# A change to a kernel

A Trainium2 kernel in raw Bass. Each change is traced through the code before it is run; then its result is given, and at the end why.

## The inputs

From the reference program:

~~~python
D_MODEL = 1024
BATCH = 1
SEQ = 256
DEPTH = 1
MIX_WIDTH = D_MODEL
MOBA_HEAD_DIM = 64
MOBA_WIDTH = MIX_WIDTH // 2
MOBA_HEADS = MOBA_WIDTH // MOBA_HEAD_DIM
MOBA_BLOCK = 256
MOBA_TOPK = 3
MOBA_Q_CHUNK = 64
GDN_HEAD_DIM = 128
GDN_WIDTH = MIX_WIDTH - MOBA_WIDTH
GDN_HEADS = GDN_WIDTH // GDN_HEAD_DIM
GDN_CONV = 4
GDN_CHUNK = 64
N_GROUPS = 4
EXPERTS_PER_GROUP = 8
EXPERT_TOPK = 2
EXPERT_FF = D_MODEL // 4
RMS_EPS = 1e-6
IN_SPLITS = (MOBA_WIDTH, MOBA_WIDTH, MOBA_WIDTH, 3 * GDN_WIDTH, GDN_WIDTH, GDN_HEADS, GDN_HEADS)
IN_PROJ_WIDTH = 3 * MOBA_WIDTH + 4 * GDN_WIDTH + 2 * GDN_HEADS
GRID_W = 64
CTX_LEN = 256
HEAD_DIM = 64
A_HEADS = 8
A_KV_HEADS = 2
A_WINDOW = 128
A_BLOCK = 128
B_HEADS = 8
NA_MAX_KH = 8
NA_KW = 16
NA_ROW_BLOCK = 2
A_WIDTH = A_HEADS * HEAD_DIM
A_KV_WIDTH = A_KV_HEADS * HEAD_DIM
B_WIDTH = B_HEADS * HEAD_DIM
MIX_WIDTH_2 = A_WIDTH + B_WIDTH
IN_COLS = A_WIDTH + 2 * A_KV_WIDTH + 3 * B_WIDTH
N_MOD = 6
ROPE_BASE = 10000.0
EPS = 1e-6
def setup_inputs(seed=0):
    out = dict(first_inputs(seed))
    for name, value in second_inputs(seed + 1).items():
        if name != "x":
            out[name + "_2"] = value
    return out
def setup_inputs(seed=0):
    import zlib
    import numpy as np
    out = dict(_drawn_inputs(seed))
    spreads = {}
    factors = {'gdn_norm': 3.549,
     'final_norm': 2.919,
     'b_mod_2': 3.455,
     'norm1_g_2': 6.725,
     'qn_a_2': 8.0,
     'kn_a_2': 8.0,
     'sink_a_2': 8.0,
     'qn_b_2': 8.0,
     'kn_b_2': 8.0,
     'rpb_b_2': 25.646,
     'on_a_2': 13.955,
     'on_b_2': 19.901,
     'norm2_g_2': 3.933}
    for name, (base, spread) in spreads.items():
        noise = np.random.default_rng([zlib.crc32(name.encode()), seed]).standard_normal(out[name].shape)
        drawn = base * np.exp(spread * noise) if base else spread * noise
        out[name] = __import__('jax').numpy.asarray(drawn.astype(out[name].dtype))
    for name, factor in factors.items():
        out[name] = (out[name] * factor).astype(out[name].dtype)
    return out
~~~

## The kernel

This version passes the check below. Parts that the changes do not touch are left out, as marked.

~~~python
from contextlib import ExitStack
import concourse.bass as bass
import numpy as np
from concourse import mybir
F32 = mybir.dt.float32
F32R = mybir.dt.float32r
I32 = mybir.dt.int32
ALU = mybir.AluOpType
ACT = mybir.ActivationFunctionType
AX = mybir.AxisListType.X
P = 128
T = 256
NB = T // P
D = 1024
KD = D // P
# ... lines 16 to 19 left out
MH, MD = 8, 64
# ... lines 21 to 24 left out
NG, EG, NE, FF = 4, 8, 32, 256
NR = NG + NE
SLOTS = 32
EPG = P // SLOTS
ROUNDS = T // SLOTS
PASSES = NE // EPG
GRID = 64
AH, BH, HD = 8, 8, 64
# ... lines 33 to 36 left out
SLOT = 2048
NS = 8
MU = 12
LEVELS = 7
PAIRS_A = (0, 5, 1, 4, 2, 7, 3, 6)
ROUTE_POWER = 4
# ... lines 43 to 49 stand in the diff
        full = np.zeros((P, a.shape[1]), np.float32)
        full[:a.shape[0]] = a
        at[name] = (sum(c.shape[1] for c in cols), a.shape[1])
# ... lines 53 to 68 left out
    put("slots", np.tile(np.tile(np.arange(SLOTS), EPG)[None], (P, 1)))
# ... lines 70 to 101 left out
def two_blocks(nc, consts, where, i, out):
    with ExitStack() as ctx:
        def sb(name, shape, dt=F32):
            return ctx.enter_context(nc.sbuf_tensor(name, shape, dt))
        def sem(name):
            return ctx.enter_context(nc.semaphore(name))
# ... lines 108 to 112 left out
        xres = sb("residual", [P, NB, D])
        parts, end = {}, 0
        with ExitStack() as place:
            for name, first, shape in (("hidden_parts", 2048, [P, 2, 2, 512]), ("unit_parts0", 8192, [P, 2, SLOT]),
                                       ("unit_parts1", 13824, [P, 2, SLOT]), ("column_parts", 17920, [P, 2, KD, T]),
                                       ("unit_parts2", 22016, [P, 2, SLOT])):
                if first > end:
                    place.enter_context(nc.sbuf_tensor(f"before_{name}", [P, first - end], F32))
# ... lines 121 to 126 left out
        modT = sb("mod_cols", [P, 48, 2])
# ... lines 128 to 135 left out
        def ar(a, *dims):
            n = int(np.prod(dims))
            v = arena[:, a:a + n]
            if len(dims) == 1:
                return v
            names = "abcd"[:len(dims)]
            return v.rearrange(f"p ({' '.join(names)}) -> p {' '.join(names)}", **dict(zip(names[1:], dims[1:])))
# ... lines 143 to 158 left out
        csil = ar(25380, KD, 32)
        rows = ar(25636, P)
# ... lines 161 to 167 stand in the diff
        Ysb = ar(14848, 2, 512)
# ... lines 169 to 180 stand in the diff
        oT, h3T = ar(0, KD, T), ar(0, KD, T)
        hnx = ar(4096, NB, D)
        xgain = ar(8192, NB, D)
# ... lines 184 to 186 left out
        kcaT, kcbT = ar(18688, 1, T), ar(18944, 4, T)
# ... lines 188 to 192 left out
        PSV = [ctx.enter_context(nc.psum_tensor(f"psv{n}", [P, 512], F32)) for n in range(3)]
        PSA = [ctx.enter_context(nc.psum_tensor(f"psa{n}", [P, 512], F32)) for n in range(3)]
        PSX = [ctx.enter_context(nc.psum_tensor(f"psx{n}", [P, 512], F32)) for n in range(2)]
        rpb_pad = nc.dram_tensor("rpb_pad", (BH, 1024), F32, kind="Internal").ap()
        out_sum_ready, out_sum_added = sem("out_sum_ready"), sem("out_sum_added")
        tokens_gained = sem("tokens_gained")
        route_gained, logits_ready = map(sem, ("route_gained", "logits_ready"))
        halves_scaled, parts_squared = sem("halves_scaled"), sem("parts_squared")
        s_ident, s_const, s_gain, s_gate, s_rows, s_small, s_wr = map(sem, ("s_ident", "s_const", "s_gain", "s_gate", "s_rows", "s_small", "s_wr"))
        s_x = [sem(f"s_x{b}") for b in range(NB)]
        s_ctx, s_fin_bc, s_ffn_bc, s_out = map(sem, ("s_ctx", "s_fin_bc", "s_ffn_bc", "s_out"))
        s_pad0, s_pad1, s_pad2, s_bias_rows, bias_done = map(sem, ("s_pad0", "s_pad1", "s_pad2", "s_bias_rows", "bias_done"))
        v_ready, v_free, a_ready, a_free = map(sem, ("v_ready", "v_free", "a_ready", "a_free"))
        mod_ready, mod_copied = sem("mod_ready"), sem("mod_copied")
        power_req, power_done, dve_chain, act_chain = map(sem, ("power_req", "power_done", "dve_chain", "act_chain"))
        moe_unit_used, moe_onehots_picked = sem("moe_unit_used"), sem("moe_onehots_picked")
        ctx_landed, ctx_ready, ctx_copied = map(sem, ("ctx_landed", "ctx_ready", "ctx_copied"))
        ctx_a_landed, ctx_a_ready, ctx_a_copied = map(sem, ("ctx_a_landed", "ctx_a_ready", "ctx_a_copied"))
        unit_landed = [sem(f"unit_landed{n}") for n in range(NS)]
        expert_landed = [sem(f"expert_landed{n}") for n in range(MU)]
        unit2_landed = [sem(f"unit2_landed{n}") for n in range(NS)]
        squares_done, rows_normed, pad_done, silu_done, conv_done, qk_squares_done, qk_normed = map(
            sem, ("squares_done", "rows_normed", "pad_done", "silu_done", "conv_done", "qk_squares_done", "qk_normed"))
        log_decay_done, decay_rows_done, decay_exp_done, decay_arg_done, decay_done, csil_ready, csil_done, softplus_req, softplus_done = map(
            sem, ("log_decay_done", "decay_rows_done", "decay_exp_done", "decay_arg_done", "decay_done", "csil_ready", "csil_done", "softplus_req",
                  "softplus_done"))
        corner_zeroed = sem("corner_zeroed")
        level_masked, moba_values_done, moba_values_copied = map(sem, ("level_masked", "moba_values_done", "moba_values_copied"))
        moba_max_done, moba_exp_done, moba_probs_done, delta_out_done, first_block_done, attention_added = map(
            sem, ("moba_max_done", "moba_exp_done", "moba_probs_done", "delta_out_done", "first_block_done", "attention_added"))
        route_exp_req, route_exp_done, chosen_done, trips_ready = map(
            sem, ("route_exp_req", "route_exp_done", "chosen_done", "trips_ready"))
        moe_onehots_done, moe_tokens_ready, moe_tokens_copied, moe_scatter_ready, moe_scatter_copied, moe_gate_up_done, moe_silu_done, moe_hidden_done, moe_hidden_turned, moe_hidden_copied, moe_down_done, moe_down_copied, moe_sums_ready, moe_sums_added = map(
            sem, ("moe_onehots_done", "moe_tokens_ready", "moe_tokens_copied", "moe_scatter_ready", "moe_scatter_copied", "moe_gate_up_done", "moe_silu_done", "moe_hidden_done", "moe_hidden_turned", "moe_hidden_copied", "moe_down_done",
                  "moe_down_copied", "moe_sums_ready", "moe_sums_added"))
        scores2_done, exps2_done, turned2_done, probs2_copied, heads_squared = map(sem, ("scores2_done", "exps2_done", "turned2_done", "probs2_copied", "heads_squared"))
        upper_done, lower_done, columns_split = map(sem, ("upper_done", "lower_done", "columns_split"))
# ... lines 230 to 261 left out
        trips_i = sb("trips", [P, 2], I32)
# ... lines 263 to 265 left out
        def unit512(lst, w, c0, ncols=512):
            kk = SLOT // ncols
            for k0 in range(0, KD, kk):
                lst.append((ncols, w[k0 * P:(k0 + kk) * P, c0:c0 + ncols].rearrange("(k p) n -> p k n", p=P)))
        w_in = i["w_in"].rearrange("l d n -> (l d) n")
        w_mod = i["w_mod_2"].rearrange("l d n -> (l d) n")
        w_out = i["w_out"].rearrange("l d n -> (l d) n")
        for c0 in (1536, 2048, 2560):
            unit512(pre, w_in, c0)
        pre.append((8, w_in[:, 3584:3592].rearrange("(k p) n -> p k n", p=P)))
        for c0 in (1024, 0, 512, 3072):
# ... lines 277 to 281 left out
        w_in2 = i["w_in_2"].rearrange("l d n -> (l d) n")
# ... lines 283 to 285 left out
        def mod_part(n):
            return (mp if n < MOD_LAST else late_mp)[:, n % 2, :]
        out_banks = (PSA[0], PSA[1], PSA[2], PSX[0])
        def mview(n):
            return ring[:, mslot[n], :] if n < NS else xslot[:, n - NS, :]
# ... lines 291 to 296 stand in the diff
                up_half, pair = divmod(n, 4)
                src = (w_gate, w_up)[up_half][bass.ds(e0, EPG), :, :].rearrange("e (p k) f -> p e (k f)", k=KD)
                sp.dma_start(v, src[:, :, pair * 2 * FF:(pair + 1) * 2 * FF]).then_inc(expert_landed[n], 32)
            else:
                half, fc = divmod(n - KD, 2)
                src = w_down[bass.ds(e0, EPG), fc * P:(fc + 1) * P, half * 512:half * 512 + 512]
                sp.dma_start(v, src.rearrange("e p d -> p e d")).then_inc(expert_landed[n], 32)
        post = []
        w_out2 = i["w_out_2"].rearrange("l d n -> (l d) n")
# ... lines 306 to 315 stand in the diff
        for n in range(FP):
            unit512(post, wg2, n * 256, 256)
            unit512(post, wu2, n * 256, 256)
            post.append((D, wd2[n * 256:(n + 1) * 256, :].rearrange("(k p) n -> p k n", p=P)))
        def slot_view(n, ncols, src):
# ... lines 321 to 340 left out
        at = {}
        freed, freed2 = [], []
        @block.tensor
        def _(pe):
# ... lines 345 to 361 left out
            def unit(k=1):
                nonlocal nu
                got = []
                for _ in range(k):
                    pe.wait_ge(unit_landed[nu % NS], 16 * (nu // NS + 1))
                    ncols, src = pre[nu]
# ... lines 368 to 389 left out
            def keep_busy(bank, n):
                for _ in range(n):
                    pe.matmul(bank[0:32, 0:KD * 32], csil[:, 0, :], csil.rearrange("p k c -> p (k c)"), start=True, stop=True)
# ... lines 393 to 423 left out
            def mod_products(n, units, freed):
                if n == 0:
                    pe.wait_ge(csil_done, 1)
                bank = mod_bank
                if n > 0:
                    pe.wait_ge(mod_copied, n)
                for r in range(2):
                    for j in range(4):
                        k = 4 * r + j
                        mm = pe.matmul(bank[32 * j:32 * j + 32, :], csil[:, k, :], units[r][:, j, :],
                                       start=(r == 0), stop=(r == 1))
                mm.then_inc(mod_ready, 1)
                freed.extend([(mod_ready, n + 1)] * 2)
            def mod_sums(n):
                pe.wait_ge(mod_copied, n + 1)
                bank = v_bank()
                if n in MOD_GATES:
                    pe.matmul(bank[:], c("sumrow"), mod_part(n), start=True, stop=True).then_inc(v_ready, 1)
                else:
                    for cc in range(4):
                        mm = pe.matmul(bank[:, 2 * cc:2 * cc + 2], mod_part(n)[:, cc * P:(cc + 1) * P], c("sum2"),
                                       start=True, stop=True)
                    mm.then_inc(v_ready, 1)
                at["mod", n] = nv
# ... lines 448 to 659 left out
            for kp in range(2):
                turn_pair(xres, kp, v_bank()).then_inc(v_ready, 1)
# ... lines 662 to 667 left out
            for kp in range(2, 4):
                turn_pair(xres, kp, v_bank()).then_inc(v_ready, 1)
            for half in range(2):
                freed.extend([(out_sum_ready, 2 * half + 2)] * 2)
            mXT, mCT, mG, mHT, mY, mSc = PSA[0:2], PSV[0], PSV[1], PSV[2], (PSA[2], PSX[0]), (PSX[1], PSV[0])
            def ctx_a(b, k0, k1):
                for k in range(k0, k1):
                    mm = pe.matmul(mY[b][:, 0:256], hTc[:, k, b * P:(b + 1) * P], cw_ka[:, k, :],
# ... lines 676 to 685 stand in the diff
            turn_pair(hnc, 0, a_bank()).then_inc(a_ready, 1)
            turn_pair(hnc, 1, a_bank()).then_inc(a_ready, 1)
            pe.wait_ge(v_free, nv)
# ... lines 689 to 698 stand in the diff
            pe.matmul(bank[:, 0:NE], c("before"), sel[:, 0, :], start=True, stop=True)
            pe.matmul(bank[:, NE:2 * NE], c("ones"), sel[:, 0, :], start=True, stop=False)
            pe.matmul(bank[:, NE:2 * NE], c("before"), sel[:, 1, :], start=False, stop=True).then_inc(v_ready, 1)
            bank = v_bank()
            pe.matmul(bank[:, 0:NE], c("ones"), sel[:, 0, :], start=True, stop=False)
            pe.matmul(bank[:, 0:NE], c("ones"), sel[:, 1, :], start=False, stop=True).then_inc(v_ready, 1)
            pe.wait_ge(rows_normed, 3)
            def turn_weights(t):
                pe.wait_ge(moe_onehots_done, t + 1)
                for b in range(NB):
                    mm = pe.transpose(mCT[:, b * P:(b + 1) * P], PdC[:, b, :, :].rearrange("p e s -> p (e s)"), ident)
                mm.then_inc(moe_scatter_ready, 1)
            def expert_pass(t, first=False):
                pe.wait_ge(moe_onehots_picked, t + 1)
                if not first:
                    pe.wait_ge(moe_tokens_copied, 2 * t)
                    pe.wait_ge(ctx_copied, t)
                for half in range(2):
                    for kk in range(4):
                        k = 4 * half + kk
                        for b in range(NB):
                            mm = pe.matmul(mXT[half][:, kk * P:(kk + 1) * P], h2[:, b, k * P:(k + 1) * P],
                                           Pd[:, b, :, :].rearrange("p e s -> p (e s)"), start=(b == 0), stop=(b == 1))
                    mm.then_inc(moe_tokens_ready, 1)
                if first:
                    pe.wait_ge(v_free, nv)
                else:
# ... lines 726 to 758 stand in the diff
                for half in range(2):
                    for fc in range(2):
                        n = KD + 2 * half + fc
                        pe.wait_ge(expert_landed[n], 32 * t + 32)
# ... lines 763 to 768 left out
                for half in range(2):
                    pe.wait_ge(moe_down_copied, 2 * t + 1 + half)
# ... lines 771 to 775 left out
            expert_pass(0, first=True)
            pe.wait_ge(trips_ready, 1)
# ... lines 778 to 792 stand in the diff
                at["t", b] = nv, na
            for n, (k, ncols) in enumerate(((1, 256), (2, 512), (2, 512), (2, 512), (2, 512))):
                units = [unit2(nu2 + m) for m in range(k)]
                for b in range(NB):
# ... lines 797 to 800 left out
                    for kk in range(KD):
                        mm = pe.matmul(bank[:, 0:ncols], hTx[:, kk, b * P:(b + 1) * P], units[kk // (KD // k)][:, kk % (KD // k), :],
# ... lines 803 to 810 stand in the diff
                for cp in range(0, len(heads), 2):
                    bank = v_bank()
                    for m, cc in enumerate(heads[cp:cp + 2]):
# ... lines 814 to 819 stand in the diff
            turn_heads(lambda b, cc: cA[:, b, 0:128], [0])
            pe.wait_ge(qk2_normed, 3)
# ... lines 822 to 827 stand in the diff
            turn_heads(lambda b, cc: pB[:, b, cc * P:(cc + 1) * P], [0, 1, 2, 3])
            pe.wait_ge(v_free, nv)
            pe.wait_ge(a_free, na)
            SB = at["SB"] = (PSA[na % 3], PSA[(na + 2) % 3], PSA[(na + 1) % 3], PSV[2])
# ... lines 832 to 871 left out
            def values2(p):
                steps = []
                for n in (2 * p, 2 * p + 1):
# ... lines 875 to 878 left out
                    r0, c0 = HD * (h % 2), P * (h // 2)
# ... lines 880 to 1000 left out
        def _(sp):
# ... lines 1002 to 1004 left out
            def stream(first, end):
                for n in range(first, end):
                    ncols, src = pre[n]
# ... lines 1008 to 1027 left out
            sp.dma_start(head4[:, 0, :], v("A_log").broadcast_to((P, 4))).then_inc(s_small, 16)
            sp.dma_start(head4[:, 1, :], v("dt_bias").broadcast_to((P, 4))).then_inc(s_small, 16)
            for n, name in enumerate(("qn_a_2", "kn_a_2", "qn_b_2", "kn_b_2")):
                sp.dma_start(qkn[:, n, :], v(name).broadcast_to((P, HD))).then_inc(s_small, 16)
            sp.dma_start(sink[:], v("sink_a_2").broadcast_to((P, AH))).then_inc(s_small, 16)
            for which in range(2):
                c0 = (2 + 3 * which) * D
                sp.dma_start(gbc[:, which, :], v("b_mod_2")[:, c0:c0 + D].broadcast_to((P, D))).then_inc(s_gate, 16)
# ... lines 1036 to 1038 left out
            stream(4, early)
            sp.wait_ge(a_ready, at["z"])
            load_expert_unit(sp, 9, 0)
# ... lines 1042 to 1060 stand in the diff
                elif n in (KD + 1, KD + 3):
                    sp.wait_ge(moe_down_done, 2 * t - 1 if n == KD + 1 else 2 * t)
                else:
# ... lines 1064 to 1074 stand in the diff
            with sp.Fori(2, trips) as t:
                sp.reg_mov(first_expert, (t & (PASSES - 1)) * EPG)
                e0 = sp.snap(first_expert, min_val=0, max_val=NE - EPG)
                sp.reg_mov(first_column, (t & (PASSES - 1)) * CTX_W + CTX_C0)
                c0 = sp.snap(first_column, min_val=CTX_C0, max_val=CTX_C0 + (PASSES - 1) * CTX_W)
                for n in range(MU):
                    expert_slot_free(n, t)
# ... lines 1082 to 1093 stand in the diff
                b, half = divmod(m, 2)
                sp.wait_ge(result_done, m + 1)
                sp.dma_start(out[0, b * P:(b + 1) * P, half * 512:half * 512 + 512],
                             xres[:, b, half * 512:half * 512 + 512]).then_inc(s_out, 16)
            sp.wait_ge(s_out, 16 * 2 * NB)
        @block.scalar
        def _(act):
            na = 0
            nch = 0
            def link(ins):
                nonlocal nch
                nch += 1
                ins.then_inc(act_chain, 1)
                act.wait_ge(act_chain, nch)
# ... lines 1108 to 1114 left out
            def squares(src, dst):
                for b in range(NB):
                    act.activation(dst[:, b, :], src[:, b, :], ACT.Square, accum_out=ss[:, b:b + 1]).then_inc(squares_done, 1)
            def turned(dst, scale=None, shift=None, pairs=(1, 3)):
# ... lines 1119 to 1177 left out
            def x_mod(n):
                act.wait_ge(mod_ready, n + 1)
                if n >= 2:
                    act.wait_ge(v_ready, at["mod", n - 2])
                act.activation(mod_part(n), mod_bank[:], ACT.Copy).then_inc(mod_copied, 1)
# ... lines 1183 to 1233 left out
            act.wait_ge(v_ready, at["S"])
            act.dma_start(ffn_bc, v("ffn_norm").broadcast_to((P, D))).then_inc(s_ffn_bc, 16)
            for n in MOD_DELTA[1:]:
                x_mod(n)
            act.wait_ge(v_ready, at["delta"])
            act.dma_start(hnc[:], v("ctx_2").rearrange("a (b p) d -> p (a b) d", p=P)).then_inc(s_ctx, 16)
            act.wait_ge(s_ctx, 16)
# ... lines 1241 to 1248 stand in the diff
            for b in range(NB):
                ins = act.activation(h2[:, b, :], h2[:, b, :], ACT.Copy, scale=rstd[:, b:b + 1])
                if b == 0:
                    turned(hTc, modA[:, 1, :], modT[:, 0:KD, 1], pairs=range(2, KD // 2))
            ins.then_inc(rows_normed, 1)
            def a_out(dsts):
                for dst in dsts:
                    bank = a_take()
                    act.activation(dst, bank[:, 0:dst.shape[1]], ACT.Copy).then_inc(a_free, 1)
            act.wait_ge(s_pad2, 16)
# ... lines 1259 to 1264 stand in the diff
                for half in range(2):
                    act.wait_ge(moe_tokens_ready, 2 * t + 1 + half)
                    act.activation(XT[:, 4 * half:4 * half + 4, :], mXT[half][:].rearrange("p (k s) -> p k s", k=4),
                                   ACT.Copy).then_inc(moe_tokens_copied, 1)
                def weights_out():
                    act.wait_ge(moe_scatter_ready, t + 1)
                    act.activation(CT[:], mCT[:, 0:NB * P], ACT.Copy).then_inc(moe_scatter_copied, 1)
                if not first:
                    act.wait_ge(moe_sums_ready, 4 * t)
                    weights_out()
                    act.wait_ge(moe_hidden_done, t)
# ... lines 1276 to 1284 stand in the diff
                    act.activation(Ysb[:, half, :], mY[half][:], ACT.Copy).then_inc(moe_down_copied, 1)
                for n in range(2 * NB):
                    half, b = divmod(n, NB)
                    act.wait_ge(parts_squared, 4 * t + n + 2)
                    act.wait_ge(moe_sums_added, 4 * t + n + 1)
                    act.activation(xjunk, xres[:, b, half * 512:half * 512 + 512], ACT.Square, accum_out=part_ss[:, n:n + 1])
                    act.wait_ge(halves_scaled, 4 * t + n + 1)
                    act.activation(xgt[:, n % 2, :], xgt[:, n % 2, :], ACT.Square,
                                   accum_out=part_ss[:, 4 + n:5 + n]).then_inc(parts_squared, 1)
            act.sem_inc(parts_squared, 2)
            expert_pass(0, first=True)
            act.wait_ge(trips_ready, 1)
            trips = value_trips(act)
            with act.Fori(1, trips) as t:
                expert_pass(t)
            act.wait_ge(moe_sums_added, 4 * trips)
            def turned_block(dst, b, scale, shift=None):
                bank = a_take()
                for kk in range(4):
                    k = 4 + kk
                    d_, b_ = dst[:, k, b * P:(b + 1) * P], bank[:, kk * P:(kk + 1) * P]
                    if shift is None:
                        ins = act.activation(d_, b_, ACT.Copy, scale=scale[:, k:k + 1])
# ... lines 1308 to 1315 stand in the diff
                for r2 in range(2):
                    for odd in range(2):
                        src = bass.AP(tensor=rpb_pad.tensor, offset=(7 - 2 * b - r2) * GRID + 1024 * odd,
# ... lines 1319 to 1321 left out
                        act.dma_start(heads, src).then_inc(s_bias_rows, 16)
            act.wait_ge(first_block_done, NB)
            a_out([pA[:, b, 512:768] for b in range(NB)])
            for b in range(NB):
                bank = a_take()
# ... lines 1327 to 1332 stand in the diff
                    act.wait_ge(values2_copied, k - 1)
                act.activation(sqo[:, k % 2, :, :], PSX[k % 2][:].rearrange("p (c t) -> p c t", c=4),
                               ACT.Square).then_inc(heads_squared, 1)
            def exps2(n):
                SB = at["SB"]
# ... lines 1338 to 1385 left out
        def _(dve):
            nv = nch = nrs = nsq = 0
            vec = nc.vector
            def link(ins):
                nonlocal nch
                nch += 1
                ins.then_inc(dve_chain, 1)
                dve.wait_ge(dve_chain, nch)
# ... lines 1394 to 1405 left out
            def turned(dst, scale=None, shift=None):
# ... lines 1407 to 1496 left out
            def mod_cols(n):
                bank = v_take()
                if n in MOD_GATES:
                    which, half = n // 10, n % 2
                    dve.wait_ge(s_gate, 32)
                    gv = gbc[:, which, half * 512:half * 512 + 512]
                    vec.tensor_tensor(gv, gv, bank[:], ALU.add).then_inc(v_free, 1)
                else:
                    vec.tensor_tensor(modT[:, 4 * n:4 * n + 4, :], bank[:, 0:8].rearrange("p (k r) -> p k r", k=4),
                                      bcol[:, 4 * n:4 * n + 4].unsqueeze(2).broadcast_to((P, 4, 2)),
                                      ALU.add).then_inc(v_free, 1)
# ... lines 1508 to 1532 left out
            def level_w(n):
# ... lines 1534 to 1540 left out
                dst = Xc if n == 0 else Wc
# ... lines 1542 to 1665 left out
            f1, f2, wi, oh2, comb = f(346, NB), f(348, NB), f(350, NB, EG), f(366, NB, EG), f(382, NB, NG, EG)
            pos, cmax = f(446, NB, NE), f(510, 1)
# ... lines 1668 to 1710 left out
            slots = c("slots").rearrange("p (e s) -> p e s", e=EPG).unsqueeze(1).broadcast_to((P, NB, EPG, SLOTS))
# ... lines 1712 to 1728 left out
            link(vec.tensor_tensor(oh2[:], s8[:], oh1[:], ALU.subtract))
            link(vec.tensor_tensor(wi[:], oh1[:], over(f1, EG), ALU.mult))
# ... lines 1731 to 1762 stand in the diff
                        dve.wait_ge(moe_sums_ready, 4 * t + n + 1)
                        if n > 0 or not first:
                            dve.wait_ge(moe_sums_added, 4 * t + n)
                        xv = xres[:, b, half * 512:half * 512 + 512]
                        vec.tensor_tensor(xv, xv, mSc[b][:], ALU.add).then_inc(moe_sums_added, 1)
                        dve.wait_ge(moe_sums_added, 4 * t + n + 1)
                        dve.wait_ge(parts_squared, 4 * t + n + 1)
                        vec.tensor_tensor(xgt[:, n % 2, :], xv, fin_bc[:, half * 512:half * 512 + 512],
# ... lines 1771 to 1782 stand in the diff
                for k in range(4):
                    d_, b_ = dst[:, k, b * P:(b + 1) * P], bank[:, k * P:(k + 1) * P]
                    if shift is None:
# ... lines 1786 to 1790 left out
            dve.wait_ge(parts_squared, 4 * trips + 2)
# ... lines 1792 to 1795 left out
            vec.scalar_tensor_tensor(both_rstd[:, 2:4], both_rstd[:, 0:2], EPS, both_ss[:, 2:4],
                                     ALU.mult, ALU.add).then_inc(power_req, 1)
            nrs += 1
            link(vec.tensor_tensor(xgain[:, 1, :], xres[:, 1, :], fin_bc, ALU.mult))
            dve.wait_ge(power_done, nrs)
            for b in range(NB):
# ... lines 1802 to 1808 stand in the diff
            dve.wait_ge(first_block_done, NB)
            dve.wait_ge(v_free, nv)
# ... lines 1811 to 1853 left out
            dve.wait_ge(ctx_a_copied, NB)
            dve.wait_ge(ctx_copied, trips)
# ... lines 1856 to 1860 left out
            dve.wait_ge(qk2_normed, 4)
            qk_norm([cB[:, b, 0:512] for b in range(NB)], None, 3, False)
# ... lines 1863 to 1868 stand in the diff
                    vec.tensor_copy(dst[:, cp:cp + w_, :],
                                    bank[:, 0:w_ * T].rearrange("p (k t) -> p k t", k=w_)).then_inc(v_free, 1)
# ... lines 1871 to 1900 left out
            def max2(n):
# ... lines 1902 to 1904 left out
                src = at["SB"][n % 4][:]
# ... lines 1906 to 2058 left out
~~~

## The check

Each version is built for the chip and then run in the instruction-level simulator with its race detector on. The run must end, and the outputs must be finite and agree with the reference within bounds. A version can fail by a data race, a semaphore race, a deadlock, NaN or inf, wrong values, a read of memory that it has not written, or a refusal by the build. The simulator fills memory that was never written with NaN and refuses most reads of bytes that still belong to an earlier tile. The race detector takes semaphore waits and drains, with what follows from them, as order. Queue order serves between TensorE's matmuls and transposes, except in the row-tile case below; on another engine it does not order a compute instruction's write after an earlier compute instruction's read, whatever the distance. It also counts as data races, when nothing orders them, two engines on one PSUM bank and 32-partition quadrant, reads included; two matmuls from different row tiles of one tiling mode into one bank and quadrant; and two Pool instructions in which different Q7 cores both read or both write the same 16 partitions, the cores being counted from each operand's start partition. A wait on an engine's compute instruction covers its earlier compute instructions. Most reads of SBUF or PSUM bytes last written under another tensor's name are refused, padding included.

## Change 1, to the kernel above

~~~diff
--- before.py
+++ after.py
@@ -43,7 +43,7 @@
 HEAD_POWERS = (12, 13)
 MOD_LEVELS, MOD_DELTA, MOD_LAST = (0, 1, 2, 3, 4, 5, 6, 7), (8, 9, 10), 11
 MOD_GATES = (4, 5, 10, 11)
-CTX_C0, CTX_W, CTX_EARLY = 1280, 128, 6
+CTX_C0, CTX_W = 1280, 128
 def constants():
     cols, at = [], {}
     def put(name, a):
@@ -161,7 +161,7 @@
         padr = ar(25764, 1024)
         gbc = ar(26788, 2, D)
         xslot = ar(0, 4, SLOT)
-        h2, xT = ar(8192, NB, D), ar(10240, KD, T)
+        h2, xT = ar(8192, NB, D), ar(20004, KD, T)
         XT = ar(12288, KD, P)
         sg, hid, hidT, CT = ar(13312, FF), ar(13568, FF), ar(13824, FF), ar(14080, NB * P)
         Pd, PdC = ar(14336, NB, EPG, SLOTS), ar(14592, NB, EPG, SLOTS)
@@ -169,12 +169,14 @@
         posall, comball = ar(15872, NB, ROUNDS * NE), ar(16384, NB, ROUNDS * NE)
         ffn_bc, fin_bc = ar(16896, D), ar(17920, D)
         rt = ar(18944, 1024)
-        sqc = ar(14372, NB, D)
+        sqc, sqx = ar(8192, NB, D), ar(22180, NB, D)
         xgt, xjunk = ar(25764, 2, 512), ar(24740, 512)
         hnc, hTc = ar(12288, NB, D), ar(22180, KD, T)
         cA = ar(24228, NB, 256)
         cB = ar(20004, NB, 1024)
-        cw, cw_ka = ar(10240, KD, CTX_W), ar(20004, KD, 256)
+        cw, cw_ka = ar(16896, KD, CTX_W), ar(10240, KD, 256)
+        first_places = {5: (ar(14848, 2, 512), ar(15872, 2, 512)), 6: (ar(20004, 2, 512), ar(21028, 2, 512)),
+                        7: (ar(13312, 2, 512), ar(25636, 2, 512))}
         hTx = ar(0, KD, T)
         E2, PT2 = ar(24740, 4, 512), ar(22052, 4, 512)
         sqo, sqs = ar(4096, 2, 4, P), ar(5120, 4, P)
@@ -291,6 +293,14 @@
         w_gate = i["w_gate"].rearrange("l g e d f -> (l g e) d f")
         w_up = i["w_up"].rearrange("l g e d f -> (l g e) d f")
         w_down = i["w_down"].rearrange("l g e f d -> (l g e) f d")
+        def first_view(n, e):
+            if n in first_places:
+                return first_places[n][e // 2][:, e % 2, :]
+            return mview(n)[:, e * 512:e * 512 + 512]
+        def load_first_place(sp, n):
+            src = w_up[0:EPG].rearrange("e (p k) f -> p e (k f)", k=KD)
+            for m in range(2):
+                sp.dma_start(first_places[n][m], src[:, 2 * m:2 * m + 2, (n - 4) * 2 * FF:(n - 3) * 2 * FF]).then_inc(expert_landed[n], 16)
         def load_expert_unit(sp, n, e0):
             v = mview(n).rearrange("p (e n) -> p e n", e=EPG)
             if n < KD:
@@ -306,10 +316,10 @@
         wg2 = i["w_gate_2"].rearrange("l d n -> (l d) n")
         wu2 = i["w_up_2"].rearrange("l d n -> (l d) n")
         wd2 = i["w_down_2"].rearrange("l d n -> (l d) n")
-        unit512(post, w_mod, MOD_LAST * 512)
         unit512(post, w_in2, 512, 256)
         for c0 in (0, 1280, 768, 1792):
             unit512(post, w_in2, c0)
+        unit512(post, w_mod, MOD_LAST * 512)
         for n in range(2):
             unit512(post, w_out2, n * 512)
         FP = FFN // 256
@@ -676,10 +686,10 @@
                                    start=(k == 0), stop=(k == KD - 1))
                 if k1 == KD:
                     mm.then_inc(ctx_a_ready, 1)
-            def ctx_b():
+            def ctx_b(bank):
                 for b in range(NB):
                     for k in range(KD):
-                        mm = pe.matmul(mXT[0][:, b * CTX_W:(b + 1) * CTX_W], hTc[:, k, b * P:(b + 1) * P], cw[:, k, :],
+                        mm = pe.matmul(bank[:, b * CTX_W:(b + 1) * CTX_W], hTc[:, k, b * P:(b + 1) * P], cw[:, k, :],
                                        start=(k == 0), stop=(k == KD - 1))
                 mm.then_inc(ctx_ready, 1)
             pe.wait_ge(rows_normed, 2)
@@ -689,10 +699,11 @@
             route(4, KD)
             turn_pair(hnc, 2, a_bank()).then_inc(a_ready, 1)
             turn_pair(hnc, 3, a_bank()).then_inc(a_ready, 1)
+            at["context turned"] = na
             pe.wait_ge(a_free, na)
             pe.wait_ge(ctx_a_landed, 16)
             pe.wait_ge(out_sum_added, 2 * NB)
-            ctx_a(0, 0, CTX_EARLY)
+            ctx_a(0, 0, KD)
             sel = rt[:, 0:NB * NE].rearrange("p (b e) -> p b e", b=NB)
             pe.wait_ge(chosen_done, 1)
             bank = v_bank()
@@ -726,33 +737,29 @@
                     pe.wait_ge(moe_sums_added, 4 * t)
                     turn_weights(t)
                     pe.wait_ge(moe_tokens_copied, 2 * t + 1)
-                    pe.wait_ge(ctx_landed, 16 * t + 16)
-                    ctx_b()
+                    pe.wait_ge(ctx_landed, 16 * t)
+                    ctx_b(mXT[0])
                     pe.wait_ge(moe_hidden_done, t)
                 pe.wait_ge(moe_tokens_copied, 2 * t + 2)
                 for n in range(KD):
                     pe.wait_ge(expert_landed[n], 32 * t + 32)
-                    w = mview(n).rearrange("p (e n) -> p e n", e=EPG)
                     up_half, pair = divmod(n, 4)
                     f0 = up_half * FF
                     for kk in range(2):
                         for e in range(EPG):
+                            w = first_view(n, e) if first else mview(n)[:, e * 512:e * 512 + 512]
                             mm = pe.matmul(mG[32 * e:32 * e + 32, f0:f0 + FF], XT[:, 2 * pair + kk, 32 * e:32 * e + 32],
-                                           w[:, e, kk * FF:(kk + 1) * FF],
+                                           w[:, kk * FF:(kk + 1) * FF],
                                            start=(pair == 0 and kk == 0), stop=(pair == 3 and kk == 1))
                     mm.then_inc(moe_unit_used if n < KD - 1 else moe_gate_up_done, 1)
                 if first:
-                    ctx_a(0, CTX_EARLY, KD)
-                    ctx_a(1, 0, KD)
-                    pe.wait_ge(ctx_landed, 16)
-                    ctx_b()
                     turn_weights(0)
                 pe.wait_ge(moe_hidden_done, t + 1)
                 for fc in range(2):
                     mm = pe.transpose(mHT[:, fc * P:(fc + 1) * P], hid[:, fc * P:(fc + 1) * P], ident)
                 mm.then_inc(moe_hidden_turned, 1)
                 if first:
-                    pe.wait_ge(ctx_a_copied, NB)
+                    pe.wait_ge(ctx_a_copied, 1)
                 else:
                     pe.wait_ge(moe_down_copied, 2 * t)
                 pe.wait_ge(moe_hidden_copied, t + 1)
@@ -778,15 +785,16 @@
             trips = value_trips(pe)
             with pe.Fori(1, trips) as t:
                 expert_pass(t)
+            pe.wait_ge(moe_down_copied, 2 * trips)
+            ctx_a(1, 0, KD)
             pe.wait_ge(moe_sums_added, 4 * trips)
-            pe.wait_ge(ctx_copied, trips)
+            pe.wait_ge(ctx_landed, 16 * trips)
+            ctx_b(PSX[1])
             def unit2(n):
                 pe.wait_ge(unit2_landed[n % NS], 16 * (n // NS + 1))
                 ncols, src = post[n]
                 return slot_view(NPRE + n, ncols, src)
-            mod_products(MOD_LAST, [unit2(0), unit2(1)], freed2)
-            nu2 = 2
-            keep_busy(PSX[0], 8)
+            nu2 = 0
             for b in range(NB):
                 pe.wait_ge(rows_normed, 4 + b)
                 turn_block(hnx, b)
@@ -803,8 +811,6 @@
                                        start=(kk == 0), stop=(kk == KD - 1))
                     mm.then_inc(a_ready, 1)
                     at["proj2", n, b] = na
-                if n == 0:
-                    mod_sums(MOD_LAST)
                 nu2 += k
                 freed2.extend([(a_ready, na)] * k)
             def turn_heads(src_of, heads):
@@ -814,6 +820,9 @@
                         for b in range(NB):
                             mm = pe.transpose(bank[:, m * T + b * P:m * T + b * P + P], src_of(b, cc), ident)
                     mm.then_inc(v_ready, 1)
+            pe.wait_ge(ctx_copied, trips)
+            mod_products(MOD_LAST, [unit2(nu2), unit2(nu2 + 1)], freed2)
+            nu2 += 2
             pe.wait_ge(qk2_normed, 1)
             turn_heads(lambda b, cc: pA[:, b, 512:640], [0])
             pe.wait_ge(qk2_normed, 2)
@@ -822,6 +831,7 @@
             turn_heads(lambda b, cc: pA[:, b, cc * P:(cc + 1) * P], [0, 1, 2, 3])
             pe.wait_ge(qk2_normed, 4)
             turn_heads(lambda b, cc: pB[:, b, 512 + cc * P:512 + (cc + 1) * P], [0, 1, 2, 3])
+            mod_sums(MOD_LAST)
             pe.wait_ge(qk2_normed, 5)
             turn_heads(lambda b, cc: cB[:, b, cc * P:(cc + 1) * P], [0, 1, 2, 3])
             pe.wait_ge(qk2_normed, 6)
@@ -1042,19 +1052,31 @@
             stream(early, NPRE - 4)
             sp.wait_ge(v_ready, at["scores"])
             load_expert_unit(sp, 10, 0)
-            sp.wait_ge(moba_values_done, MH)
-            sp.dma_start(cw_ka, w_in2[:, 512:768].rearrange("(k p) n -> p k n", p=P)).then_inc(ctx_a_landed, 16)
             stream(NPRE - 4, NPRE)
             sp.wait_ge(delta_out_done, 1)
             load_expert_unit(sp, 8, 0)
             load_expert_unit(sp, 11, 0)
+            sp.dma_start(cw_ka, w_in2[:, 512:768].rearrange("(k p) n -> p k n", p=P)).then_inc(ctx_a_landed, 16)
             def ctx_columns(c0):
                 return w_in2[:, bass.ds(c0, CTX_W)].rearrange("(k p) n -> p k n", p=P)
-            for n in range(NS):
+            def ring_place_free(n):
                 sp.wait_ge(*freed[NPRE - NS + n])
+            for n in range(4):
+                ring_place_free(n)
                 load_expert_unit(sp, n, 0)
+            sp.wait_ge(v_ready, at["delta"])
+            sp.wait_ge(delta_out_done, 1)
+            load_first_place(sp, 5)
+            ring_place_free(4)
+            load_expert_unit(sp, 4, 0)
             sp.wait_ge(logits_ready, 1)
-            sp.dma_start(cw, ctx_columns(CTX_C0)).then_inc(ctx_landed, 16)
+            load_first_place(sp, 6)
+            sp.wait_ge(a_ready, at["context turned"])
+            sp.wait_ge(s_pad2, 16)
+            load_first_place(sp, 7)
+            for n in first_places:
+                ring_place_free(n)
+                load_expert_unit(sp, n, EPG)
             def expert_slot_free(n, t):
                 if n == KD - 1:
                     sp.wait_ge(moe_gate_up_done, t)
@@ -1064,11 +1086,11 @@
                     k = n + 1 if n < KD else (8 if n == KD else 9)
                     sp.wait_ge(moe_unit_used, 9 * t + (k - 9))
             for n in range(MU):
-                if n == KD:
-                    sp.wait_ge(ctx_ready, 1)
+                if n == 3:
                     sp.dma_start(cw, ctx_columns(CTX_C0 + CTX_W)).then_inc(ctx_landed, 16)
-                expert_slot_free(n, 1)
-                load_expert_unit(sp, n, EPG)
+                if n not in first_places:
+                    expert_slot_free(n, 1)
+                    load_expert_unit(sp, n, EPG)
             sp.wait_ge(trips_ready, 1)
             trips = value_trips(sp)
             first_expert, first_column = sp.alloc_register("first_expert"), sp.alloc_register("first_column")
@@ -1082,12 +1104,12 @@
                     load_expert_unit(sp, n, e0)
                     if n == 3:
                         sp.dma_start(cw, ctx_columns(c0)).then_inc(ctx_landed, 16)
+            sp.wait_ge(moe_gate_up_done, trips)
+            sp.dma_start(cw, ctx_columns(CTX_C0)).then_inc(ctx_landed, 16)
             for n, (ncols, src) in enumerate(post):
                 if n - NS >= len(freed2):
                     return
-                if n < NS:
-                    sp.wait_ge(moe_gate_up_done, trips)
-                else:
+                if n >= NS:
                     sp.wait_ge(*freed2[n - NS])
                 sp.dma_start(slot_view(NPRE + n, ncols, src), src).then_inc(unit2_landed[n % NS], 16)
             for m in range(2 * NB):
@@ -1241,8 +1263,9 @@
             for b in range(NB):
                 act.activation(sqc[:, b, :], hnc[:, b, :], ACT.Square, accum_out=ss5[:, b:b + 1]).then_inc(squares_done, 1)
             act.wait_ge(out_sum_added, 2 * NB)
-            squares(xres, sqc)
+            squares(xres, sqx)
             act.dma_start(fin_bc, v("final_norm").unsqueeze(0).broadcast_to((P, D))).then_inc(s_fin_bc, 16)
+            act.wait_ge(squares_done, 6)
             turned(hTc, modA[:, 1, :], modT[:, 0:KD, 1], pairs=range(2))
             act.wait_ge(tokens_gained, 1)
             act.wait_ge(power_done, ROUTE_POWER)
@@ -1259,6 +1282,9 @@
             act.wait_ge(route_exp_req, 1)
             act.activation(rt[:, 136:146], rt[:, 136:146], ACT.Exp).then_inc(route_exp_done, 1)
             mXT, mCT, mG, mHT, mY = PSA[0:2], PSV[0], PSV[1], PSV[2], (PSA[2], PSX[0])
+            def context_out(b):
+                act.wait_ge(ctx_a_ready, b + 1)
+                act.activation(cA[:, b, :], mY[b][:, 0:256], ACT.Copy).then_inc(ctx_a_copied, 1)
             def expert_pass(t, first=False):
                 if not first:
                     act.wait_ge(moe_gate_up_done, t)
@@ -1276,9 +1302,7 @@
                 act.wait_ge(moe_gate_up_done, t + 1)
                 act.activation(sg[:], mG[:, 0:FF], ACT.Silu).then_inc(moe_silu_done, 1)
                 if first:
-                    for b in range(NB):
-                        act.wait_ge(ctx_a_ready, b + 1)
-                        act.activation(cA[:, b, :], mY[b][:, 0:256], ACT.Copy).then_inc(ctx_a_copied, 1)
+                    context_out(0)
                     weights_out()
                 for half in range(2):
                     act.wait_ge(moe_down_done, 2 * t + 1 + half)
@@ -1308,8 +1332,7 @@
                     else:
                         ins = act.activation(d_, b_, ACT.Identity, scale=scale[:, k:k + 1], bias=shift[:, k:k + 1])
                 ins.then_inc(a_free, 1)
-            act.wait_ge(parts_squared, 4 * trips + 2)
-            x_mod(MOD_LAST)
+            context_out(1)
             for b in range(NB):
                 turned_block(hTx, b, modA[:, 0, :], modT[:, 0:KD, 0])
             for b in range(NB):
@@ -1327,6 +1350,8 @@
                 act.activation(pA[:, b, 0:512].rearrange("p (c v d) -> p v c d", c=4, v=2),
                                bank[:].rearrange("p (v c d) -> p v c d", c=4, v=2), ACT.Copy).then_inc(a_free, 1)
             a_out([pB[:, b, c0:c0 + 512] for c0 in (512, 0, 1024) for b in range(NB)])
+            act.wait_ge(parts_squared, 4 * trips + 2)
+            x_mod(MOD_LAST)
             def head_squares(k):
                 act.wait_ge(values2_done, 8 * (k + 1))
                 if k >= 2:
@@ -1731,32 +1756,26 @@
             link(vec.tensor_tensor(oh2[:], oh2[:], over(f2, EG), ALU.mult))
             link(vec.tensor_tensor(wi[:], wi[:], oh2[:], ALU.add))
             link(vec.tensor_tensor(comb[:], g4, wi.unsqueeze(2).broadcast_to((P, NB, NG, EG)), ALU.mult))
-            for r in range(ROUNDS):
-                vec.tensor_scalar(posall[:, :, r * NE:(r + 1) * NE], pos[:], -1.0 - SLOTS * r, None, ALU.add)
-                ins = vec.tensor_copy(comball[:, :, r * NE:(r + 1) * NE], comb.rearrange("p b g e -> p b (g e)"))
-            link(ins)
+            combs = comb.rearrange("p b g e -> p b (g e)")
             mG, mHT, mSc = PSV[1], PSV[2], (PSX[1], PSV[0])
-            def expert_pass(t, c0, first=False):
-                def columns_out():
-                    dve.wait_ge(ctx_ready, t + 1)
-                    vec.tensor_copy(cB[:, :, bass.ds(c0, CTX_W)],
-                                    PSA[0][:, 0:NB * CTX_W].rearrange("p (b n) -> p b n", b=NB)).then_inc(ctx_copied, 1)
-                if not first:
-                    dve.wait_ge(moe_scatter_ready, t)
-                    now = posall[:, :, bass.ds(t * EPG, EPG)].unsqueeze(3).broadcast_to((P, NB, EPG, SLOTS))
-                    vec.tensor_tensor(Pd[:], now, slots, ALU.is_equal).then_inc(moe_onehots_picked, 1)
-                weight = comball[:, :, bass.ds(t * EPG, EPG)].unsqueeze(3).broadcast_to((P, NB, EPG, SLOTS))
+            def onehots(t, ready):
+                now = posall[:, :, bass.ds(t * EPG, EPG)].unsqueeze(3).broadcast_to((P, NB, EPG, SLOTS))
+                dve.wait_ge(moe_scatter_ready, ready)
+                vec.tensor_tensor(Pd[:], now, slots, ALU.is_equal).then_inc(moe_onehots_picked, 1)
+            def weighted(v, t):
                 dve.wait_ge(moe_onehots_picked, t + 1)
-                vec.tensor_tensor(PdC[:], weight, Pd[:], ALU.mult).then_inc(moe_onehots_done, 1)
-                if not first:
-                    columns_out()
+                vec.tensor_tensor(PdC[:], v.unsqueeze(3).broadcast_to((P, NB, EPG, SLOTS)), Pd[:],
+                                  ALU.mult).then_inc(moe_onehots_done, 1)
+            def columns_out(bank, c0, n):
+                dve.wait_ge(ctx_ready, n)
+                vec.tensor_copy(cB[:, :, bass.ds(c0, CTX_W)],
+                                bank[:, 0:NB * CTX_W].rearrange("p (b n) -> p b n", b=NB)).then_inc(ctx_copied, 1)
+            def hidden_out(t):
                 dve.wait_ge(moe_silu_done, t + 1)
                 vec.tensor_tensor(hid[:], sg[:], mG[:, FF:2 * FF], ALU.mult).then_inc(moe_hidden_done, 1)
-                if first:
-                    dve.wait_ge(ctx_a_ready, NB)
-                    columns_out()
                 dve.wait_ge(moe_hidden_turned, t + 1)
                 vec.tensor_copy(hidT[:], mHT[:, 0:FF]).then_inc(moe_hidden_copied, 1)
+            def sums(t, first=False):
                 for half in range(2):
                     for b in range(NB):
                         n = 2 * half + b
@@ -1771,12 +1790,26 @@
                                           ALU.mult).then_inc(halves_scaled, 1)
             dve.wait_ge(s_fin_bc, 16)
             dve.wait_ge(s_pad2, 16)
-            expert_pass(0, 0, first=True)
+            weighted(combs[:, :, 0:EPG], 0)
+            hidden_out(0)
+            for r in range(ROUNDS):
+                vec.tensor_scalar(posall[:, :, r * NE:(r + 1) * NE], pos[:], -1.0 - SLOTS * r, None, ALU.add)
+                ins = vec.tensor_copy(comball[:, :, r * NE:(r + 1) * NE], combs)
+            link(ins)
+            onehots(1, 1)
+            sums(0, first=True)
             trips = value_trips(dve)
-            first_column = dve.alloc_register("first_column")
+            first_column, next_pass = dve.alloc_register("first_column"), dve.alloc_register("next_pass")
             with dve.Fori(1, trips) as t:
                 dve.reg_mov(first_column, (t & (PASSES - 1)) * CTX_W)
-                expert_pass(t, dve.snap(first_column, min_val=0, max_val=(PASSES - 1) * CTX_W))
+                c0 = dve.snap(first_column, min_val=0, max_val=(PASSES - 1) * CTX_W)
+                dve.reg_mov(next_pass, (t + 1) & (PASSES * ROUNDS - 1))
+                following = dve.snap(next_pass, min_val=0, max_val=PASSES * ROUNDS - 1)
+                weighted(comball[:, :, bass.ds(t * EPG, EPG)], t)
+                columns_out(PSA[0], c0, t)
+                hidden_out(t)
+                onehots(following, t + 1)
+                sums(t)
             dve.wait_ge(moe_sums_added, 4 * trips)
             def turned_block(dst, b, scale, shift=None):
                 bank = v_take()
@@ -1802,7 +1835,7 @@
                 vec.tensor_scalar(hnx[:, b, :], xgain[:, b, :], both_rstd[:, 2 + b:3 + b], None, ALU.mult).then_inc(rows_normed, 1)
             for b in range(NB):
                 turned_block(hTx, b, modA[:, 0, :], modT[:, 0:KD, 0])
-            mod_cols(MOD_LAST)
+            columns_out(PSX[1], 0, trips)
             for b in range(NB):
                 vec.tensor_scalar(xres[:, b, :], xgain[:, b, :], both_rstd[:, b:b + 1], None,
                                   ALU.mult).then_inc(first_block_done, 1)
@@ -1863,6 +1896,8 @@
             dve.wait_ge(qk2_normed, 5)
             qk_norm([pB[:, b, 0:512] for b in range(NB)], [at["proj2", 3, b] for b in range(NB)], 2, False, 0.125)
             for dst, chunks in ((kaT, 1), (kcaT, 1), (qaT, 4), (kbT, 4), (kcbT, 4), (qbT, 4)):
+                if dst is kcbT:
+                    mod_cols(MOD_LAST)
                 for cp in range(0, chunks, 2):
                     w_ = min(2, chunks - cp)
                     bank = v_take()
~~~

### Trace

1. The hunks in order:
- `CTX_EARLY` is removed.
- Arena places: `xT` moves to 20004..22052; `sqc` to 8192..10240; new `sqx` is at 22180; `cw` is at 16896..17920 (8*128 = 1024 words); `cw_ka` is at 10240..12288. `first_places` holds 5 (14848..16896), 6 (20004..22052) and 7 (13312..14336, 25636..26660).
- New helpers `first_view` and `load_first_place`.
- `post` carries the last mod unit pair after the projections.
- PE: `ctx_b(bank)`; the whole of `ctx_a(0)` is early; pass 0 loses `ctx_a(1)` and `ctx_b`; pass t waits for `ctx_landed` at `16 * t`; a final `ctx_a(1)` and `ctx_b(PSX[1])`; `mod_products` and `mod_sums` are later.
- SP: first loads go to the new places, second loads of 5, 6 and 7 are early, and `cw` loads are shifted by one.
- ACT: `squares(xres, sqx)`, a wait for 6 squares, `context_out`, a later `x_mod`.
- DVE: the pass is split into `weighted`, `columns_out`, `hidden_out`, `onehots` and `sums`; `mod_cols` is later.

2. Can the data of place 5 be overwritten before use? Ysb (14848) is written by ACT after `moe_down_done`. `posall` and `comball` (15872, 16384) are written by DVE after `hidden_out(0)`, which waits for `moe_silu_done` 1; that follows `moe_gate_up_done` 1, so PE has read the place. Pd and PdC end at 14848. Closed.

3. Place 6 covers `xT`. SP waits for `logits_ready`, after the routing matmuls. The old `cB` writer in these words is DVE's `columns_out`, now in pass 1 at the earliest. Closed.

4. Place 7 covers the upper half of `hnc`, sg, hid, hidT, CT, rows and the start of `padr` and `xgt`. SP waits for `a_ready` at "context turned" and for `s_pad2`. sg, hid, hidT and CT are written after `moe_gate_up_done` 1 or what follows it; `xgt` is written in `sums(0)`, later still. `csil` ends at 25636, just below. Closed.

5. `sqc` now covers `h2`, and `sqx` covers `hTc`. ACT's wait `squares_done, 6` precedes its first `turned(hTc...)`, which closes the second. For `h2`, the DVE lines that write it are left out, so nothing is concluded.

6. `expert_landed[5..7]`: `load_first_place` gives 16 + 16, and the later `load_expert_unit(sp, n, EPG)` gives 32 on the same semaphore. In front of the second load stands `ring_place_free(n)`, which is a wait for earlier PE work. PE's pass 0 waits for `expert_landed[n]` >= 32. Could the second load's 32 meet it first? Nothing printed makes SP wait for the first landing or for PE's use. The Trainium skill's DMA page states that completion is not FIFO per issuing engine and that two DMAs in flight sharing one semaphore can pass a wait early. This is a hazard on timing: it needs the later DMA to post before the earlier ones. It stays open as a possible semaphore race.

7. `cw`: the first load is column block 1, issued at n == 3 after `moe_unit_used` >= 3 (n = 2, t = 1: 9 + 3 - 9). The words were `ffn_bc`, whose use for `h2` precedes the token matmuls. Pass 1 waits for `ctx_landed` 16. At t = 2 the reload follows `moe_unit_used` >= 12, and PE issued pass 1's `ctx_b` before those units. The last load follows `moe_gate_up_done` at `trips`, and total landings are (trips - 1) + 1 = trips. Closed.

8. One-hots: `onehots(1, 1)` waits for `moe_scatter_ready` 1, given by `turn_weights(0)` after the token matmuls of pass 0. Picked becomes 2, which pass 1 needs. In the loop, `onehots(following, t + 1)` waits for PE's `turn_weights(t)`, which follows pass t's token matmuls. PdC is rewritten by the same DVE only after that wait. Closed.

9. `ctx_copied`. Increments: only `columns_out` after `dve.wait_ge(ctx_ready, n)`. Formerly pass 0 called it, so the count was t on entry to pass t. Now pass 0 has none; the loop calls `columns_out(PSA[0], c0, t)` with t = 1, and the final call passes `trips`. The total is (trips - 1) + 1 = trips, matching the final waits for `trips`.

10. Does the waiting side of the loop follow? In PE's `expert_pass`, in lines that no hunk touches, stands `if not first:` with `pe.wait_ge(moe_tokens_copied, 2 * t)` and `pe.wait_ge(ctx_copied, t)`. At t = 1 this needs `ctx_copied` >= 1 before pass 1's token matmuls.
- The first `columns_out` is in DVE's pass 1, behind `ctx_ready` >= 1.
- `ctx_ready` is incremented only in `ctx_b`. Its calls are `ctx_b(mXT[0])` in the `not first` branch, later in the same pass on PE, and `ctx_b(PSX[1])` after the loop.
- The call in `if first:` was removed; only `turn_weights(0)` is left there.

So PE waits for DVE's copy, and DVE waits for PE's product that stands behind PE's own wait.

11. Can another increment break it? The final waits `ctx_copied, trips` on PE and DVE match exactly the printed increments, and before the change they matched one per pass. An unseen extra increment would contradict the old count too. Could the loop be skipped? `cw` must bring column blocks 1 to 7 in passes 1 to 7 (`PASSES` = 32 / 4 = 8), so at least passes 1 to 7 run. The block at t = 1 is met on every schedule.

12. The late mod work: `freed2` gets 1 + 8 projection entries, then 2, and `post` has the same order. `mod_sums(MOD_LAST)` sits before the kcbT heads on PE, and `mod_cols` sits before `kcbT` in DVE's list; the v banks are taken in the same order. ACT's `x_mod` comes after the pB copies, and PE issues those projections before the products. Closed.

13. Ranking. Step 6 is a possible early pass of a wait in pass 0, dependent on DMA timing or on how strictly the detector treats one queue. Step 10 is a circular wait at pass 1 on every schedule. The forecast is a deadlock: PE stops at `pe.wait_ge(ctx_copied, t)` with t = 1 while DVE stops at `ctx_ready` 1. A semaphore race on `expert_landed[5..7]` is the alternative.

Verdict before the run: it deadlocks (chance of passing: 3 in 100).

### Result

The version failed with a semaphore race.

~~~text
SemaphoreRace: PE (I-1242) waits for semaphore $157 expert_landed6 >= 32, which can be met by SP (I-3553) (incremented it to 16), SP (I-3554) (incremented it to 32) and also by SP (I-3562) (incremented it to 64): on hardware the wait may pass after either.
~~~

## Trying a fix

Step 6 found this: the message's 16 and 32 are `load_first_place(sp, 6)`, and its 64 is the 32 from `load_expert_unit(sp, n, EPG)`. SP must wait for the first landing in all three places. The circular wait of step 10 is mended too.

~~~diff
--- before.py
+++ after.py
@@ -724,5 +724,5 @@
                 if not first:
                     pe.wait_ge(moe_tokens_copied, 2 * t)
-                    pe.wait_ge(ctx_copied, t)
+                    pe.wait_ge(ctx_copied, t - 1)
                 for half in range(2):
                     for kk in range(4):
@@ -1077,4 +1077,5 @@
             for n in first_places:
                 ring_place_free(n)
+                sp.wait_ge(expert_landed[n], 32)
                 load_expert_unit(sp, n, EPG)
             def expert_slot_free(n, t):
~~~

The new SP wait orders the second increments after the 32 that PE counts, for 5, 6 and 7; the first loads are already issued, so it cannot block for good. `ctx_copied` holds t - 1 on entry to pass t, which protects the previous product in `PSA[0]`; pass 1 waits for 0. The main risk is a fault that the first one hid, such as `sqc` over `h2`, whose writers are left out. Chance of passing: 77 in 100.

The patched version passed the check.

The run confirms that the patched version passes; it was not run on a chip. The `expert_landed` edit cures the reported fault. It gives up an overlap: SP issues each second load of 5, 6 and 7, and whatever stands behind it, only after that place's first landing. "SP must wait for the first landing" is too strong: separate semaphores would also do. "Whose writers are left out" is also too broad: ACT's in-place scaling of `h2` is printed, and only the other writers are not, so the safety of `sqc` over `h2` rests on the passing run and not on the printed lines. No run tested either edit alone, so the deadlock and the need for `t - 1` are not proven by a run.

## Why change 1 failed

The message reports a breach of this rule: an increment that a wait did not count, and by which it can also be met, must be ordered after the wait or after the increments that it counted. The Trainium skill's DMA page supports it: DMAs in flight on one semaphore can fill each other's count. By that page a chip could be harmed too, because PE could multiply with weights that have not landed; this was not run on one.

Before the change, `expert_slot_free(n, 1)` stood in front of the second load. PE gives the count that it waits for only after PE's own wait for the first landing.

The trace in hindsight. Step 6 found the reported fault, including the missing wait, but left it open as "a hazard on timing". Step 13 then ranked it below the deadlock as "possible". That assumed a race must show itself in timing, while the check asks only whether order exists, and step 6 had already shown that nothing printed supplies it. PE's wait also stands in pass 0, ahead of the pass 1 block, so it is met first.

The arithmetic of steps 9 to 11 holds. In pass 1 `pe.wait_ge(ctx_copied, t)` needs a copy that depends on a later `ctx_b`. The run stopped earlier, so this deadlock was not run. The patched version waits for `t - 1`, the number of copies made by the passes before pass t. `moe_onehots_picked` at `t + 1` already orders PSA[0] from pass 2 on, since `onehots(following, t + 1)` follows `columns_out` on DVE.

Step 11's "on every schedule" holds only if the run gets past pass 0.

To carry over. When a prefetch is moved ahead of the wait that showed its predecessor consumed, check whether both loads still increment one semaphore. If nothing orders the later load after the consumer's wait or after the first load's landing, and the later load's increment can meet that wait in place of the first's, treat it as a certain semaphore race and rank it by where that wait stands.
